# Working buffers of the SwiGLU helper, shared by the regular expert path and the conditional overflow path

A Trainium2 kernel in Tile, reviewed for correctness before it was run.

## The reference

~~~python
import math
import jax, jax.numpy as jnp
from jax import lax
import numpy as np
D_MODEL = 1024
BATCH = 1
SEQ = 256
DEPTH = 1
D_MIX = D_MODEL
ATT_WIDTH = D_MIX // 2
RET_WIDTH = D_MIX - ATT_WIDTH
ATT_HEADS = 8
ATT_KV_HEADS = 2
ATT_HEAD_DIM = ATT_WIDTH // ATT_HEADS
IDX_HEADS = 4
IDX_DIM = 64
TOPK_MAX = 256
Q_BLOCK = 128
RET_HEADS = 4
RET_HEAD_DIM = RET_WIDTH // RET_HEADS
RET_CHUNK = 128
ROPE_BASE = 10000.0
N_BUCKETS = 32
MAX_DISTANCE = 128
N_EXPERTS = 32
TOP_K = 4
D_FF = D_MODEL
SWIGLU_ALPHA = 1.702
SWIGLU_LIMIT = 7.0
MOE_BLOCK = 256
LN_EPS = 1e-5
DN_ALPHA = (2 * DEPTH) ** 0.25
DN_BETA = (8 * DEPTH) ** -0.25
IN_SPLITS = (ATT_WIDTH, ATT_KV_HEADS * ATT_HEAD_DIM, ATT_KV_HEADS * ATT_HEAD_DIM,
             IDX_HEADS * IDX_DIM, IDX_DIM, IDX_HEADS,
             RET_WIDTH, RET_WIDTH, RET_WIDTH, RET_WIDTH)
D_IN = sum(IN_SPLITS)
kernel_name = "dsa_retention_hybrid_moe_deepnorm"
def layer_norm(x, g, b):
    xf = x.astype(jnp.float32)
    mu = jnp.mean(xf, -1, keepdims=True)
    var = jnp.mean(jnp.square(xf - mu), -1, keepdims=True)
    return ((xf - mu) * lax.rsqrt(var + LN_EPS)).astype(x.dtype) * g + b
def head_norm(y):
    yf = y.astype(jnp.float32)
    mu = jnp.mean(yf, -1, keepdims=True)
    var = jnp.mean(jnp.square(yf - mu), -1, keepdims=True)
    return ((yf - mu) * lax.rsqrt(var + LN_EPS)).astype(y.dtype)
def t5_bucket(dist):
    max_exact = N_BUCKETS // 2
    n = jnp.maximum(dist, 0)
    nf = jnp.maximum(n, 1).astype(jnp.float32)
    large = max_exact + (jnp.log(nf / max_exact) / math.log(MAX_DISTANCE / max_exact)
                         * (N_BUCKETS - max_exact)).astype(jnp.int32)
    large = jnp.minimum(large, N_BUCKETS - 1)
    return jnp.where(n < max_exact, n, large)
def rotary(x):
    L, d = x.shape[1], x.shape[-1]
    inv = 1.0 / (ROPE_BASE ** (jnp.arange(0, d, 2, dtype=jnp.float32) / d))
    ang = jnp.arange(L, dtype=jnp.float32)[:, None] * inv[None, :]
    cos = jnp.cos(ang)[None, :, None, :]
    sin = jnp.sin(ang)[None, :, None, :]
    xf = x.astype(jnp.float32)
    x1, x2 = xf[..., : d // 2], xf[..., d // 2:]
    return jnp.concatenate([x1 * cos - x2 * sin, x1 * sin + x2 * cos], -1).astype(x.dtype)
def dsa_attention(q, k, v, q_idx, k_idx, w_idx, rel_bias):
    B, L = q.shape[0], q.shape[1]
    k_sel = min(TOPK_MAX, L // 4)
    nqb = L // Q_BLOCK
    rep = ATT_HEADS // ATT_KV_HEADS
    key_pos = jnp.arange(L, dtype=jnp.int32)
    b_ix = jnp.arange(B)[:, None, None]
    def blocks(a):
        return jnp.moveaxis(a.reshape(B, nqb, Q_BLOCK, *a.shape[2:]), 1, 0)
    def one_block(args):
        qb, qib, wb, tpos = args
        rel = jax.nn.relu(jnp.einsum('bthd,bsd->bths', qib, k_idx) * IDX_DIM ** -0.5)
        score = jnp.einsum('bths,bth->bts', rel, wb).astype(jnp.float32)
        causal = key_pos[None, :] <= tpos[:, None]
        score = jnp.where(causal[None], score, -jnp.inf)
        _, idx = lax.top_k(score, k_sel)
        ks = k[b_ix, idx]
        vs = v[b_ix, idx]
        qg = qb.reshape(B, Q_BLOCK, ATT_KV_HEADS, rep, ATT_HEAD_DIM)
        logits = jnp.einsum('btgrd,btkgd->btgrk', qg, ks).astype(jnp.float32) * ATT_HEAD_DIM ** -0.5
        dist = tpos[None, :, None] - idx
        bias = rel_bias[t5_bucket(dist)].reshape(B, Q_BLOCK, k_sel, ATT_KV_HEADS, rep)
        logits = logits + jnp.moveaxis(bias, 2, -1).astype(jnp.float32)
        valid = (dist >= 0)[:, :, None, None, :]
        logits = jnp.where(valid, logits, -jnp.inf)
        p = jax.nn.softmax(logits, axis=-1).astype(v.dtype)
        o = jnp.einsum('btgrk,btkgd->btgrd', p, vs)
        return o.reshape(B, Q_BLOCK, ATT_WIDTH)
    out = lax.map(one_block, (blocks(q), blocks(q_idx), blocks(w_idx),
                              key_pos.reshape(nqb, Q_BLOCK)))
    return jnp.moveaxis(out, 0, 1).reshape(B, L, ATT_WIDTH)
def retention(q, k, v):
    B, L, H, d = q.shape
    nc = L // RET_CHUNK
    log_g = jnp.log(1.0 - 2.0 ** (-5.0 - jnp.arange(H, dtype=jnp.float32)))
    i = jnp.arange(RET_CHUNK, dtype=jnp.float32)
    diff = i[:, None] - i[None, :]
    inner_decay = jnp.where(diff[None] >= 0,
                            jnp.exp(jnp.maximum(diff, 0.0)[None] * log_g[:, None, None]), 0.0)
    q_decay = jnp.exp((i[None, :] + 1.0) * log_g[:, None])[None, :, :, None]
    k_decay = jnp.exp((RET_CHUNK - 1.0 - i[None, :]) * log_g[:, None])[None, :, :, None]
    chunk_decay = jnp.exp(RET_CHUNK * log_g)[None, :, None, None]
    def to_chunks(a):
        return a.astype(jnp.float32).reshape(B, nc, RET_CHUNK, H, d).transpose(1, 0, 3, 2, 4)
    def step(state, inp):
        qi, ki, vi = inp
        attn = jnp.einsum('bhid,bhjd->bhij', qi, ki) * inner_decay[None]
        inner = jnp.einsum('bhij,bhjv->bhiv', attn, vi)
        cross = jnp.einsum('bhid,bhdv->bhiv', qi, state) * q_decay
        new_state = state * chunk_decay + jnp.einsum('bhjd,bhjv->bhdv', ki * k_decay, vi)
        return new_state, inner + cross
    state0 = jnp.zeros((B, H, d, d), jnp.float32)
    _, out = lax.scan(step, state0, (to_chunks(q), to_chunks(k), to_chunks(v)))
    return out.transpose(1, 0, 3, 2, 4).reshape(B, L, H, d).astype(q.dtype)
def hybrid_mixer(h, w_in, ret_norm_g, w_out, rel_bias):
    B, L, _ = h.shape
    proj = h @ w_in
    cuts = np.cumsum(IN_SPLITS)[:-1].tolist()
    q_a, k_a, v_a, q_i, k_i, w_i, q_r, k_r, v_r, g_r = jnp.split(proj, cuts, axis=-1)
    attn = dsa_attention(
        q_a.reshape(B, L, ATT_HEADS, ATT_HEAD_DIM),
        k_a.reshape(B, L, ATT_KV_HEADS, ATT_HEAD_DIM),
        v_a.reshape(B, L, ATT_KV_HEADS, ATT_HEAD_DIM),
        q_i.reshape(B, L, IDX_HEADS, IDX_DIM), k_i, w_i * IDX_HEADS ** -0.5, rel_bias)
    qr = rotary(q_r.reshape(B, L, RET_HEADS, RET_HEAD_DIM))
    kr = rotary(k_r.reshape(B, L, RET_HEADS, RET_HEAD_DIM)) * RET_HEAD_DIM ** -0.5
    ret = retention(qr, kr, v_r.reshape(B, L, RET_HEADS, RET_HEAD_DIM))
    ret = head_norm(ret).reshape(B, L, RET_WIDTH) * ret_norm_g
    ret = jax.nn.silu(g_r) * ret
    return jnp.concatenate([attn, ret], axis=-1) @ w_out
def clamped_swiglu(gu):
    g, u = gu[..., :D_FF], gu[..., D_FF:]
    g = jnp.minimum(g, SWIGLU_LIMIT)
    u = jnp.clip(u, -SWIGLU_LIMIT, SWIGLU_LIMIT)
    return (u + 1.0) * (g * jax.nn.sigmoid(g * SWIGLU_ALPHA))
def moe(h, w_router, b_router, w_gate_up, b_gate_up, w_down, b_down):
    B, L, D = h.shape
    N = B * L
    hf = h.reshape(N, D)
    logits = hf @ w_router + b_router
    top_val, top_idx = lax.top_k(logits, TOP_K)
    gates = jax.nn.softmax(top_val.astype(jnp.float32), axis=-1).astype(h.dtype)
    e_flat = top_idx.reshape(-1).astype(jnp.int32)
    tok_flat = jnp.arange(N * TOP_K, dtype=jnp.int32) // TOP_K
    g_flat = gates.reshape(-1)
    order = jnp.argsort(e_flat)
    e_sorted = e_flat[order]
    counts = jnp.zeros((N_EXPERTS,), jnp.int32).at[e_flat].add(1)
    starts = jnp.cumsum(counts) - counts
    padded = (counts + MOE_BLOCK - 1) // MOE_BLOCK * MOE_BLOCK
    pends = jnp.cumsum(padded)
    pstarts = pends - padded
    rank = jnp.arange(N * TOP_K, dtype=jnp.int32) - starts[e_sorted]
    dest = pstarts[e_sorted] + rank
    n_blocks = -(-(N * TOP_K) // MOE_BLOCK) + N_EXPERTS
    P = n_blocks * MOE_BLOCK
    row_tok = jnp.full((P,), N, jnp.int32).at[dest].set(tok_flat[order])
    row_gate = jnp.zeros((P,), h.dtype).at[dest].set(g_flat[order])
    block_start = jnp.arange(n_blocks, dtype=jnp.int32) * MOE_BLOCK
    block_exp = jnp.minimum(jnp.searchsorted(pends, block_start, side='right'),
                            N_EXPERTS - 1).astype(jnp.int32)
    def one_block(args):
        tok, gate, e = args
        xb = jnp.take(hf, tok, axis=0, mode='fill', fill_value=0)
        gu = xb @ w_gate_up[e] + b_gate_up[e]
        y = clamped_swiglu(gu) @ w_down[e] + b_down[e]
        return y * gate[:, None]
    ys = lax.map(one_block, (row_tok.reshape(n_blocks, MOE_BLOCK),
                             row_gate.reshape(n_blocks, MOE_BLOCK), block_exp))
    out = jnp.zeros((N, D), h.dtype).at[row_tok].add(ys.reshape(P, D), mode='drop')
    return out.reshape(B, L, D)
def setup_inputs(seed: int = 0) -> dict:
    key = jax.random.key(seed)
    ks = jax.random.split(key, 20)
    f32 = jnp.float32
    D = D_MODEL
    nrm = lambda k, s: jax.random.normal(k, s, f32)
    col_scale = np.ones((D_IN,), np.float32)
    offs = np.concatenate([[0], np.cumsum(IN_SPLITS)])
    for j in (2, 8):
        col_scale[offs[j]:offs[j + 1]] = DN_BETA
    w_in = nrm(ks[3], (DEPTH, D, D_IN)) * D ** -0.5 * jnp.asarray(col_scale)
    return {
        "x": nrm(ks[0], (BATCH, SEQ, D)),
        "c": nrm(ks[1], (BATCH, D)),
        "rel_bias": nrm(ks[2], (N_BUCKETS, ATT_HEADS)) * 0.5,
        "w_ada": nrm(ks[4], (DEPTH, D, 6 * D)) * D ** -0.5 * 0.2,
        "b_ada": nrm(ks[5], (DEPTH, 6 * D)) * 0.01,
        "w_in": w_in,
        "ret_norm_g": 1.0 + 0.05 * nrm(ks[6], (DEPTH, RET_WIDTH)),
        "w_out": nrm(ks[7], (DEPTH, D_MIX, D)) * D_MIX ** -0.5 * DN_BETA,
        "ln1_g": 1.0 + 0.05 * nrm(ks[8], (DEPTH, D)),
        "ln1_b": 0.01 * nrm(ks[9], (DEPTH, D)),
        "w_router": nrm(ks[10], (DEPTH, D, N_EXPERTS)) * D ** -0.5,
        "b_router": 0.01 * nrm(ks[11], (DEPTH, N_EXPERTS)),
        "w_gate_up": nrm(ks[12], (DEPTH, N_EXPERTS, D, 2 * D_FF)) * D ** -0.5 * DN_BETA,
        "b_gate_up": 0.01 * nrm(ks[13], (DEPTH, N_EXPERTS, 2 * D_FF)),
        "w_down": nrm(ks[14], (DEPTH, N_EXPERTS, D_FF, D)) * D_FF ** -0.5 * DN_BETA,
        "b_down": 0.01 * nrm(ks[15], (DEPTH, N_EXPERTS, D)),
        "ln2_g": 1.0 + 0.05 * nrm(ks[16], (DEPTH, D)),
        "ln2_b": 0.01 * nrm(ks[17], (DEPTH, D)),
    }
def reference(x, c, rel_bias, w_ada, b_ada, w_in, ret_norm_g, w_out, ln1_g, ln1_b,
              w_router, b_router, w_gate_up, b_gate_up, w_down, b_down, ln2_g, ln2_b):
    for l in range(DEPTH):
        mod = jax.nn.silu(c) @ w_ada[l] + b_ada[l]
        sh_a, sc_a, g_a, sh_f, sc_f, g_f = jnp.split(mod[:, None, :], 6, axis=-1)
        h = x * (1.0 + sc_a) + sh_a
        mix = hybrid_mixer(h, w_in[l], ret_norm_g[l], w_out[l], rel_bias)
        x = layer_norm(DN_ALPHA * x + (1.0 + g_a) * mix, ln1_g[l], ln1_b[l])
        h = x * (1.0 + sc_f) + sh_f
        ff = moe(h, w_router[l], b_router[l], w_gate_up[l], b_gate_up[l], w_down[l], b_down[l])
        x = layer_norm(DN_ALPHA * x + (1.0 + g_f) * ff, ln2_g[l], ln2_b[l])
    return x
_drawn_inputs = setup_inputs
def setup_inputs(seed=0):
    import zlib
    import numpy as np
    out = dict(_drawn_inputs(seed))
    spreads = {}
    factors = {'b_ada': 4.021,
     'ret_norm_g': 4.169,
     'ln1_b': 4.172,
     'b_router': 7.644,
     'b_gate_up': 25.749,
     'b_down': 8.0,
     'ln2_b': 5.761,
     'rel_bias': 2.757}
    for name, (base, spread) in spreads.items():
        noise = np.random.default_rng([zlib.crc32(name.encode()), seed]).standard_normal(out[name].shape)
        drawn = base * np.exp(spread * noise) if base else spread * noise
        out[name] = __import__('jax').numpy.asarray(drawn.astype(out[name].dtype))
    for name, factor in factors.items():
        out[name] = (out[name] * factor).astype(out[name].dtype)
    return out
~~~

## The kernel before

This version deadlocked:

~~~text
DeadlockException: Deadlock detected!
Tile sw_s_5947 (needed by I-5829, BassTileConditionalBlock from kernel.py::831) is waiting for a slot of tag 'act' of pool 'mk' (bufs=2); only 1 of that tag's slots is held (by act_5722), but this control-flow block can't start until as many are free as its body uses.
If the tiles on a line above must be live at the same time, raise bufs= for their tag or give some of them another tag.
  line 938, in kernel: with tile.TileContext(nc) as tc:
~~~

Parts that the change does not touch are left out, as marked.

~~~python
import math
from contextlib import ExitStack
import numpy as np
import concourse.bass as bass
import concourse.tile as tile
from concourse import mybir
F32 = mybir.dt.float32
F32R = mybir.dt.float32r
BF16 = mybir.dt.bfloat16
I32 = mybir.dt.int32
AF = mybir.ActivationFunctionType
OP = mybir.AluOpType
AX = mybir.AxisListType
SEQ, D, H = 256, 1024, 8
E, FF, CAP = 32, 1024, 64
NEG, PICKED, PAD = -1.0e30, -3.0e38, 3.0e38
ALPHA = 2.0 ** 0.25
EPS = 1e-5
RING = 6
MODS = 2
SPLIT = 192
ROUNDS = 19
def constants():
# ... lines 24 to 26 left out
    flip = ident[::-1].copy()
    below = (i[:, None] < i[None, :]).astype(f)
    acausal = np.where(i[None, :] > i[:, None], f(NEG), f(0))
    inv = (f(1.0) / (f(10000.0) ** (np.arange(0, 128, 2, dtype=f) / f(128)))).astype(f)
    ang = (np.arange(SEQ, dtype=f)[:, None] * inv[None, :]).astype(f).T
    cos = np.concatenate([np.cos(ang), np.cos(ang)]).astype(f)
    sin = np.concatenate([np.sin(ang), -np.sin(ang)]).astype(f)
# ... lines 34 to 49 left out
def layer(ctx, tc, t, out):
    nc = tc.nc
    V, A, G, T = nc.vector, nc.scalar, nc.gpsimd, nc.tensor
    keep = ctx.enter_context(tc.tile_pool(name="keep", bufs=1))
    ring = ctx.enter_context(tc.tile_pool(name="ring", bufs=RING))
    psum = ctx.enter_context(tc.tile_pool(name="psum", bufs=2, space=bass.MemoryType.PSUM))
    dram = ctx.enter_context(tc.tile_pool(name="dram", bufs=1, space=bass.MemoryType.DRAM))
    pre = ExitStack()
    wk = pre.enter_context(tc.tile_pool(name="wk", bufs=1))
    def ps(tag, shape=(128, 512), name=None):
        return psum.tile(list(shape), F32, name=name or "ps_" + tag, tag=tag, bufs=4 if tag == "g" else 2)
    def mm(o, l, r, start=True, stop=True):
        T.matmul(o, l, r, start=start, stop=stop)
    def sb(name, *shape, pool=None, dt=F32, bufs=1, tag=None):
        return (pool or wk).tile(list(shape), dt, name=name, tag=tag or name, bufs=bufs)
    load = nc.sync.dma_start
    small = A.dma_start
    def spare(name, i, dt=F32):
        return ring.tile([128, 2048], dt, name=name, tag=f"x{i}", bufs=1)
    def rtile():
        return ring.tile([128, 2048], F32, name="w", tag="w", bufs=RING)
# ... lines 71 to 97 left out
    cT = sb("cT", 128, 8, 32)
    V.tensor_copy(cT, pc[:, 0:8, None].to_broadcast([128, 8, 32]))
    mods, b_ada = {}, {}
    def mod_bias(part):
# ... lines 102 to 123 left out
    def bcast_row(dst, row, j, add):
        pb = ps("t", name="pb")
        mm(pb, ident[:, 32 * j:32 * j + 1].to_broadcast([128, 128]), row)
        V.tensor_scalar(dst, pb, add, None, op0=OP.add)
    mod_bias(0)
    pf = ps("t")
# ... lines 130 to 132 left out
    fd = dram.tile([8, 384], F32, name="fd")
# ... lines 134 to 184 left out
    sc1 = sb("sc1", 128, 8)
    V.tensor_scalar(sc1, ca[:, 2:4].rearrange("p a b -> p (a b)"), 1.0, None, op0=OP.add)
    hh = spare("hh", 0, F32R).rearrange("p (k t) -> p k t", k=8)
    hl = spare("hl", 1, F32R).rearrange("p (k t) -> p k t", k=8)
# ... lines 189 to 202 left out
    def split(w, views):
# ... lines 204 to 207 left out
        for src, dst in views:
            A.activation(dst(hi), src, AF.Copy)
            (G if i % 4 == 3 and i < 13 else V).tensor_tensor(dst(lo), src, dst(hi).bitcast(F32), op=OP.subtract)
        return hi, lo
    def w_in(c0, n):
# ... lines 213 to 260 left out
    wi = sb("wi", 128, 8)
    V.tensor_scalar(wi, pw[:, 0:8], 0.0625, None, op0=OP.mult)
    score = []
    for s in range(2):
# ... lines 265 to 308 left out
    def rotary(dst, c0, m):
        for b2 in range(2):
# ... lines 311 to 315 left out
            a = scr8[:, 1536:2048].rearrange("p (b c) -> p b c", b=2)
            V.tensor_mul(a, pr, cos[:, None, :].to_broadcast([128, 2, 256]))
            o = dst[:, 2 * b2:2 * b2 + 2]
            V.tensor_mul(o[0:64], pr[64:128], sin[64:128, None, :].to_broadcast([64, 2, 256]))
            V.tensor_mul(o[64:128], pr[0:64], sin[0:64, None, :].to_broadcast([64, 2, 256]))
            G.tensor_add(o, o, a)
        return dst
    pt_ = [m[:, 0:1536].rearrange("p (r c) -> p r c", r=4) for m in (scr9, scr10)]
    def softmax(s, r):
        n = 128 * (s + 1)
        for g in range(2):
            hs = slice(64 * g, 64 * g + 64)
            h = 4 * g + r
            bm = scr7[:, g].rearrange("p (b c) -> p b c", b=2)
            G.tensor_add(bm[:, :, 0:n], bias[:, h:h + 2, 256 - n:256], score[s][:, None, :].to_broadcast([128, 2, n]))
            pl = ps("g", (128, 2, 256), name="pl")
            for b in range(2):
# ... lines 333 to 342 left out
            for b in range(2):
                V.tensor_scalar(lg[:, b, 0:n], lg[:, b, 0:n], sm[:, b:b + 1], None, op0=OP.mult)
            pp = ps("t", (128, 2, 256), name="pp")
            for b in range(2):
                for k in range(s + 1):
                    T.transpose(pp[:, b, k * 128:(k + 1) * 128], lg[:, b, k * 128:(k + 1) * 128], ident)
            c0 = 0 if s == 0 else 128
            A.activation(pt_[g][:, r:r + 2, c0:c0 + n], pp[:, :, 0:n], AF.Copy)
    qrT = rotary(rot[:, 0], 1092, 0)
# ... lines 352 to 469 left out
    tmp8 = sb("tmp8", 128, 8)
    V.tensor_scalar(tmp8, cc.rearrange("p a b -> p (a b)"), 1.0, None, op0=OP.add)
    V.tensor_mul(ha, tmp8, lnc[:, 0:8])
    V.tensor_mul(hb, tmp8, lnc[:, 8:16])
    V.tensor_add(hb, hb, cb.rearrange("p a b -> p (a b)"))
    w_ha = sb("w_ha", 128, 8, E)
    V.tensor_tensor(w_ha, w_rt, ha[:, :, None].to_broadcast([128, 8, E]), op=OP.mult)
    def out_proj(ks, s, j):
        ss, js = slice(s * 128, (s + 1) * 128), slice(j * 512, (j + 1) * 512)
# ... lines 479 to 483 left out
    def out_all(k2):
        for s in range(2):
            for j in range(2):
                out_proj((2 * k2, 2 * k2 + 1), s, j)
    def split_wo(k2):
        wos.append(split(wo[k2], [(wo[k2], lambda d: d)]))
    pz = [[ps("g", name="pz") for _ in range(2)] for _ in range(2)]
    wos = []
    split_wo(0)
    split_wo(1)
    out_all(0)
    for h in (0, 2):
        pp = ps("t", (128, 2, 256), name="pp")
        for b in range(2):
            for s in range(2):
                T.transpose(pp[:, b, s * 128:(s + 1) * 128], rn[:, s, (h + b) * 128:(h + b + 1) * 128], ident)
        cat(4 + h, pp)
    split_wo(2)
    out_all(1)
    split_wo(3)
    out_all(2)
    part = sb("part", 128, 2, E)
    V.tensor_reduce(part[:, 0], w_ha.rearrange("p k e -> p e k"), axis=AX.X, op=OP.add)
    w_hb = sb("w_hb", 128, 8, E)
    V.tensor_tensor(w_hb, w_rt, hb[:, :, None].to_broadcast([128, 8, E]), op=OP.mult)
    V.tensor_reduce(part[:, 1], w_hb.rearrange("p k e -> p e k"), axis=AX.X, op=OP.add)
    pw = ps("s", (128, 2, 256), name="pw")
    mm(pw[:, 0, 0:E], ones, part[:, 0])
    mm(pw[:, 1, 0:E], ones, part[:, 1], True, False)
    mm(pw[:, 1, 0:E], ones[0:1, :], b_rt, False, True)
    sums = sb("sums", 128, 2, E)
    A.activation(sums, pw[:, :, 0:E], AF.Copy)
    lgt = sb("lgt", 128, 2, 36, pool=keep)
    G.memset(lgt[:, :, 0:4], PAD)
    top = sb("top", 128, 2, 8, pool=keep)
    rest = sb("rest", 128, 2, 36, pool=keep)
    msk = sb("msk", 128, 2, E, pool=keep)
    for s in range(2):
        st = sb("lst", 128, 2, 6, bufs=2)
        pr = ps("s")
        z = acc[:, s]
        for j in range(2):
            js = slice(j * 512, (j + 1) * 512)
            out_proj((6, 7), s, j)
            V.tensor_mul(z[:, js], pz[s][j], ga[:, js])
            V.scalar_tensor_tensor(z[:, js], xn[s][:, js], ALPHA, z[:, js], op0=OP.mult, op1=OP.add)
            pn = ps("t", (128, 4, 128), name="pn")
            for b in range(4):
                T.transpose(pn[:, b], z[:, j * 512 + b * 128:j * 512 + (b + 1) * 128], ident)
            zT = sb("zT", 128, 4, 128, bufs=2)
            A.activation(zT, pn, AF.Copy)
            V.bn_stats(st[:, j], z[:, js])
            for b in range(4):
                k = 4 * j + b
                mm(pr[:, 0:E], zT[:, b], w_ha[:, k], k == 0, k == 7)
        mv = sb("lmv", 128, 2, bufs=2)
        V.bn_aggr(mv, st)
        sd = sb("lsd", 128, 2, bufs=2)
        A.activation(sd[:, 0:1], mv[:, 1:2], AF.Sqrt, bias=epsc)
        V.reciprocal(sd[:, 0:1], sd[:, 0:1])
        V.tensor_scalar(sd[:, 1:2], mv[:, 0:1], -1.0, None, op0=OP.mult)
        lraw = sb("lraw", 128, E, bufs=2)
        V.scalar_tensor_tensor(lraw, sums[:, 0], sd[:, 1:2], pr[:, 0:E], op0=OP.mult, op1=OP.add)
        V.scalar_tensor_tensor(lgt[:, s, 4:36], lraw, sd[:, 0:1], sums[:, 1], op0=OP.mult, op1=OP.add)
        V.max(top[:, s], lgt[:, s])
        V.match_replace(rest[:, s], top[:, s], lgt[:, s], PICKED)
        V.tensor_scalar(msk[:, s], rest[:, s, 4:36], PICKED, None, op0=OP.is_equal)
        V.tensor_mul(sd[:, 1:2], sd[:, 0:1], sd[:, 1:2])
        A.activation(nh[:, s], z, AF.Identity, bias=sd[:, 1:2], scale=sd[:, 0:1])
        V.tensor_scalar(z, z, sd[:, 0:1], sd[:, 1:2], op0=OP.mult, op1=OP.add)
        nl.append(sb(f"nl{s}", 128, D, pool=keep, dt=F32R, tag=f"x{s}"))
        V.tensor_sub(nl[s], z, nh[:, s].bitcast(F32))
    prk = ps("s", (128, 2, 256), name="prk")
    mm(prk[:, 0, 0:E], below, msk[:, 0])
    mm(prk[:, 1, 0:E], ones, msk[:, 0], True, False)
    mm(prk[:, 1, 0:E], below, msk[:, 1], False, True)
    rk = sb("rk", 128, 2, E, pool=keep)
    V.scalar_tensor_tensor(rk, prk[:, :, 0:E], 1.0, msk, op0=OP.add, op1=OP.mult)
    gate = sb("gate", 128, 2, E, pool=keep)
    def finish_routing():
        nv0 = sb("nv0", 128, 2, pool=keep)
        den = sb("den", 128, 2, pool=keep)
        V.tensor_scalar(nv0, top[:, :, 4], -1.0, None, op0=OP.mult)
        for s in range(2):
            A.activation(gate[:, s], lgt[:, s, 4:36], AF.Exp, bias=nv0[:, s:s + 1], scale=1.0)
            V.scalar_tensor_tensor(gate[:, s], gate[:, s], 1.0, msk[:, s], op0=OP.mult, op1=OP.mult,
                                   accum_out=den[:, s:s + 1])
        V.reciprocal(den, den)
        for s in range(2):
            V.tensor_scalar(gate[:, s], gate[:, s], den[:, s:s + 1], None, op0=OP.mult)
        V.tensor_copy(ghl[:, :, :, 0], gate)
        V.tensor_sub(ghl[:, :, :, 1], gate, ghl[:, :, :, 0].bitcast(F32))
        V.scalar_tensor_tensor(late, rk, float(CAP) + 0.5, gate, op0=OP.is_gt, op1=OP.mult)
        small(out=late_d.rearrange("(s p) e -> p s e", p=128), in_=late)
        most = sb("most", 128, 1, pool=keep)
        V.tensor_reduce(most, rk, axis=AX.XY, op=OP.max)
        pm = ps("s")
        T.transpose(pm[0:1, 0:128], most, ident)
        V.tensor_reduce(most[0:1], pm[0:1, 0:128], axis=AX.X, op=OP.max)
        V.tensor_scalar(over, most[0:1], float(CAP) + 0.5, None, op0=OP.is_gt)
    ghl = sb("ghl", 128, 2, E, 2, pool=keep, dt=F32R)
    late = sb("late", 128, 2, E, pool=keep)
    late_d = dram.tile([256, E], F32, name="late_d")
    over = sb("over", 1, 1, pool=keep, dt=I32)
    gf = sb("gf", 128, D, pool=keep)
    pre.close()
    mk = ctx.enter_context(tc.tile_pool(name="mk", bufs=2))
    def half_row(r, i, j, scale):
        pb = ps("s", name="pb")
        mm(pb, ident[64:72, 64 + 2 * i + j:65 + 2 * i + j].to_broadcast([8, 128]), rows_[64:72])
        A.activation(r[:, j * 512:(j + 1) * 512], pb, AF.Copy, scale=scale)
    def residual():
        g = mk.tile([128, D], F32, name="ln1g", tag="y", bufs=1)
        b = mk.tile([128, D], F32, name="ln1b", tag="yh", bufs=1)
        for j in range(2):
            half_row(g, 0, j, ALPHA)
            half_row(b, 1, j, ALPHA)
        for s in range(2):
            G.tensor_mul(acc[:, s], acc[:, s], g)
            G.tensor_add(acc[:, s], acc[:, s], b)
    nslot = [0]
    def slot():
        i = nslot[0]
        nslot[0] += 1
        order = ("w", "w", 0, 1, 8, 7, "w", "w", 9, 6, 10, "w", "w", 2, 3, 4, 5)
        if i < ROUNDS * len(order):
            x = order[i % len(order)]
        else:
            x = [x for x in order if x != 10][(i - ROUNDS * len(order)) % (len(order) - 1)]
        return rtile() if x == "w" else spare("w", x)
    def load_up(e):
        ws = []
        for k in range(8):
            w = slot()
            load(out=w, in_=t["w_gate_up"][0, e, k * 128:(k + 1) * 128, :])
            ws.append(w)
        return ws
    def load_down(e):
        ws = []
        for i in range(4):
            w = slot().rearrange("p (j c) -> p j c", j=2)
            load(out=w, in_=down_rows(e, i))
            ws.append(w)
        return ws
    def load_down_last(e):
        ws = [slot().rearrange("p (j c) -> p j c", j=2) for _ in range(4)]
        for c in range(2):
            cs = slice(c * 512, (c + 1) * 512)
            for i in range(4):
                for js in ((slice(0, 1), slice(1, 2)) if c == 1 and i == 3 else (slice(0, 2),)):
                    load(out=ws[i][:, js, cs], in_=down_rows(e, i)[:, js, cs])
        return ws
    def down_rows(e, i):
        return t["w_down"][0, e, i * 256:(i + 1) * 256, :].rearrange("(p j) c -> p j c", j=2)
    def dispatch(quad):
        e = 4 * quad
        oh = mk.tile([128, 2, 4, CAP], F32R, name="oh", bufs=1)
        for s in range(2):
            V.tensor_tensor(oh[:, s], slots[:, None, :].to_broadcast([128, 4, CAP]),
                            rk[:, s, e:e + 4, None].to_broadcast([128, 4, CAP]), op=OP.is_equal)
        xes = [mk.tile([128, 8, 128], F32, name="xe", bufs=3) for _ in range(2)]
        for b2 in range(0, 8, 2):
            pg = ps("t", (128, 2, 256), name="pg")
            for b in range(2):
                i = b2 + b
                for s in range(2):
                    for n in (nh[:, s], nl[s]):
                        mm(pg[:, b], n[:, i * 128:(i + 1) * 128], oh[:, s].rearrange("p e c -> p (e c)"),
                           s == 0 and n is not nl[s], s == 1 and n is nl[s])
            for b in range(2):
                i = b2 + b
                for h, xe in enumerate(xes):
                    src = pg[:, b, 128 * h:128 * h + 128]
                    if h == 0:
                        V.tensor_scalar(xe[:, i], src, ha[:, i:i + 1], hb[:, i:i + 1], op0=OP.mult, op1=OP.add)
                    else:
                        A.activation(xe[:, i], src, AF.Identity, bias=hb[:, i:i + 1], scale=ha[:, i:i + 1])
        return xes, oh
    def weigh(quad, oh):
        e = 4 * quad
        ohTs, gss = [], []
        for h in range(2):
            po = ps("t", name="pohT")
            for s in range(2):
                T.transpose(po[:, s * 128:(s + 1) * 128], oh[:, s, 2 * h:2 * h + 2].rearrange("p e c -> p (e c)")
                            .bitcast(F32), ident)
            for s in range(2):
                mm(po[:, 256:260], oh[:, s, 2 * h:2 * h + 2].rearrange("p e c -> p (e c)"),
                   ghl[:, s, e + 2 * h:e + 2 * h + 2].rearrange("p e c -> p (e c)"), s == 0, s == 1)
            ohT = mk.tile([128, 256], F32R, name="ohT", bufs=3)
            A.activation(ohT, po[:, 0:256], AF.Copy)
            gs = mk.tile([128, 1], F32, name="gs", bufs=3)
            for o in range(2):
                p_ = slice(64 * o, 64 * o + 64)
                V.tensor_reduce(gs[p_], po[p_, 256 + 2 * o:258 + 2 * o], axis=AX.X, op=OP.add)
            ohTs.append(ohT)
            gss.append(gs)
        return ohTs, gss
    def swiglu(act, pg, pu):
        g = mk.tile([128, 512], F32, name="sw_g")
        s = mk.tile([128, 512], F32, name="sw_s", tag="act") if act is None else act
        u = mk.tile([128, 512], F32, name="sw_u", bufs=1)
        V.tensor_scalar(g, pg, 7.0, None, op0=OP.min)
        A.activation(s, g, AF.Sigmoid, scale=1.702)
        V.tensor_scalar(u, pu, 7.0, -7.0, op0=OP.min, op1=OP.max)
        V.tensor_mul(g, g, s)
        act = u if act is None else act
        V.scalar_tensor_tensor(act, u, 1.0, g, op0=OP.add, op1=OP.mult)
        return act
    def up(e, xe, ws):
        pg, pu = ps("g", name="pgate"), ps("g", name="pup")
        x0 = (e % 2) * CAP
        for q, p_ in ((0, pg), (2, pu)):
            for c in range(2):
                r = (4 * e + q + c) % 32
                mm(p_[64 * c:64 * c + 64], pick[:, r:r + 1].to_broadcast([96, CAP]), b_gu[e // 8], True, False)
        for k in range(8):
            w = ws[k]
            for q, p_ in ((0, pg), (2, pu)):
                for c in range(2):
                    mm(p_[64 * c:64 * c + 64], xe[:, k, x0:x0 + CAP], w[:, (q + c) * 512:(q + c + 1) * 512],
                       False, k == 7)
        act = mk.tile([128, 512], F32, name="act")
        swiglu(act, pg, pu)
        return act
    def act_t(act, aT):
        pa = ps("t", (128, 4, 128), name="pact")
        for i in range(2):
            for j in range(2):
                T.transpose(pa[:, 2 * i + j], act[:, 256 * i + j:256 * i + j + 255:2], ident)
        A.activation(aT, pa, AF.Copy)
        return aT
    def down_bias(py, e):
        for c in range(2):
            r = (2 * e + c) % 32
            mm(py[64 * c:64 * c + 64], pick[:, r:r + 1].to_broadcast([96, CAP]), b_dn[e // 16], True, False)
    def down_part(py, aT, w, i):
        for j in range(2):
            a = aT[:, 2 * (i % 2) + j, 64 * (i // 2):64 * (i // 2) + 64]
            for c in range(2):
                mm(py[64 * c:64 * c + 64], a, w[:, j, c * 512:(c + 1) * 512], False, i == 3 and j == 1)
    def down_out(py, e, y):
        o = (e % 2) * CAP
        for c in range(2):
            V.tensor_mul(y[o:o + CAP, c], py[64 * c:64 * c + 64], gf[64 * c:64 * c + 64, c * 512:(c + 1) * 512])
    def down(e, act, y, ws):
        aT = act_t(act, mk.tile([128, 4, 128], F32, name="aT"))
        py = ps("s", name="py")
        down_bias(py, e)
        for i in range(4):
            down_part(py, aT, ws[i], i)
        down_out(py, e, y)
    def parts(y, gs):
        yh = mk.tile([128, 2, 512], F32R, name="yh", bufs=1)
        yl = mk.tile([128, 2, 512], F32R, name="yl", bufs=1)
        A.activation(yh, y, AF.Copy, scale=gs)
        V.scalar_tensor_tensor(yl, y, gs, yh.bitcast(F32), op0=OP.mult, op1=OP.subtract)
        return yh, yl
    def scatter(y, op):
        ohT, gs = op
        yh, yl = parts(y, gs)
        for s in range(2):
            for c in range(2):
                p_ = ps("s", name="psc")
                mm(p_, ohT[:, s * 128:(s + 1) * 128], yh[:, c], True, False)
                mm(p_, ohT[:, s * 128:(s + 1) * 128], yl[:, c], False, True)
                o = acc[:, s, c * 512:(c + 1) * 512]
                V.tensor_add(o, o, p_)
    def overflow():
        with tc.For_i(0, E) as e:
            bgd = rows_[96:102]
            nc.sync.dma_start(out=bgd[0:4], in_=t["b_gate_up"][0, bass.ds(e, 1), :].rearrange("e (a b) -> (e a) b", b=512))
            nc.sync.dma_start(out=bgd[4:6], in_=t["b_down"][0, bass.ds(e, 1), :].rearrange("e (a b) -> (e a) b", b=512))
            gc = mk.tile([128, 2], F32, name="ov_gc", bufs=1)
            nc.sync.dma_start(out=gc, in_=late_d.rearrange("(s p) e -> p s e", p=128)[:, :, bass.ds(e, 1)]
                              .rearrange("p s e -> p (s e)"))
            for s in range(2):
                h2T = mk.tile([128, 8, 128], F32, name="h2T", tag="y", bufs=1)
                wt = mk.tile([128, 2, 512], F32, name="ov_w", tag="yl", bufs=1)
                for b4 in range(0, 8, 4):
                    pn = ps("t", (128, 4, 128), name="pn")
                    for b in range(4):
                        i = b4 + b
                        mm(pn[:, b], nh[:, s, i * 128:(i + 1) * 128], ident_r, True, False)
                        mm(pn[:, b], nl[s][:, i * 128:(i + 1) * 128], ident_r, False, True)
                        V.tensor_scalar(h2T[:, i], pn[:, b], ha[:, i:i + 1], hb[:, i:i + 1], op0=OP.mult, op1=OP.add)
                p4 = [ps("g", name="ov_p") for _ in range(4)]
                for k in range(8):
                    for q in range(4):
                        w = wt[:, q % 2]
                        nc.sync.dma_start(out=w, in_=t["w_gate_up"][0, bass.ds(e, 1), k * 128:(k + 1) * 128,
                                                                    q * 512:(q + 1) * 512].rearrange("e p c -> p (e c)"))
                        mm(p4[q], h2T[:, k], w, k == 0, False)
                for q in range(4):
                    mm(p4[q], ident[96:102, 96 + q:97 + q].to_broadcast([6, 128]), bgd, False, True)
                acts = [swiglu(None, p4[c], p4[2 + c]) for c in range(2)]
                for c in range(2):
                    act_t(acts[c], acts[c].rearrange("p (i c) -> p i c", i=4))
                py = [ps("s", name="py") for _ in range(2)]
                for i in range(4):
                    for j in range(2):
                        a = acts[i // 2][:, 128 * (2 * (i % 2) + j):128 * (2 * (i % 2) + j) + 128]
                        for c in range(2):
                            w = wt[:, c]
                            nc.sync.dma_start(out=w, in_=t["w_down"][0, bass.ds(e, 1), i * 256:(i + 1) * 256,
                                                                     c * 512:(c + 1) * 512]
                                              .rearrange("e (p j) c -> p (e j) c", j=2)[:, j])
                            mm(py[c], a, w, i == 0 and j == 0, False)
                for c in range(2):
                    mm(py[c], ident[96:102, 100 + c:101 + c].to_broadcast([6, 128]), bgd, False, True)
                    tm = mk.tile([128, 512], F32, name="sw_g")
                    V.tensor_mul(tm, py[c], gf[:, c * 512:(c + 1) * 512])
                    o = acc[:, s, c * 512:(c + 1) * 512]
                    V.scalar_tensor_tensor(o, tm, gc[:, s:s + 1], o, op0=OP.mult, op1=OP.add)
    xes, oh = dispatch(0)
    for j in range(2):
        bcast_row(gf[:, j * 512:(j + 1) * 512], rowc, 2 + j, 1.0)
    finish_routing()
    ohTs, gss = weigh(0, oh)
    acts = {}
    for e in range(E - 1):
        if e == E - 4:
            ln2 = spare("ln2", 10).rearrange("p (i c) -> p i c", i=2)
            g2, b2 = ln2[:, 0], ln2[:, 1]
            for i in range(4):
                half_row(ln2[:, i // 2], 2 + i // 2, i % 2, 1.0)
        wu = load_up(e)
        wd = load_down(e - 1) if e else None
        h = e // 2 % 2
        acts[e] = up(e, xes[h], wu), (ohTs[h], gss[h])
        if e == 0:
            residual()
        if e % 4 == 3:
            xes, oh = dispatch(e // 4 + 1)
            ohTs, gss = weigh(e // 4 + 1, oh)
        if e:
            a, op = acts.pop(e - 1)
            if e % 2 == 1:
                y = mk.tile([128, 2, 512], F32, name="y", bufs=1)
            down(e - 1, a, y, wd)
            if e % 2 == 0:
                scatter(y, op)
    wu = load_up(E - 1)
    wd = load_down(E - 2)
    wl = load_down_last(E - 1)
    act, (ohT, gs) = acts.pop(E - 2)
    r = nc.values_load(over[0:1, 0:1], min_val=0, max_val=1)
    with tc.If(r > 0):
        overflow()
    y = mk.tile([128, 2, 512], F32, name="y", bufs=1)
    yh = mk.tile([128, 2, 512], F32R, name="yh", bufs=1)
    yl = mk.tile([128, 2, 512], F32R, name="yl", bufs=1)
    ctx.enter_context(tc.manual_schedule())
    st = [mk.tile([128, 2, 6], F32, name="fst") for _ in range(2)]
    mv = mk.tile([128, 2, 2], F32, name="fmv")
    sd = mk.tile([128, 2, 2], F32, name="fsd")
    qs = [slice(64 * q, 64 * q + 64) for q in range(2)]
    halves = [slice(0, 512), slice(512, 1024)]
    def quarter(c, q):
        return slice(c * 512 + q * 256, c * 512 + q * 256 + 256)
    def last_bias(c):
        py = ps("s", name="py")
        for q in range(2):
            mm(py[qs[q], 0:256], ident[0:2, c:c + 1].to_broadcast([2, CAP]), rows_[0:2, quarter(0, q)], True, False)
        return py
    def last_part(c, i):
        for j in range(2):
            for q in range(2):
                mm(pl[c][qs[q], 0:256], aT[1][:, 2 * (i % 2) + j, 64 * (i // 2):64 * (i // 2) + 64],
                   wl[i][:, j, quarter(c, q)], False, i == 3 and j == 1)
    def last_out(c):
        for q in range(2):
            V.tensor_mul(y[CAP:, c, quarter(0, q)], pl[c][qs[q], 0:256], gf[qs[q], quarter(c, q)])
        A.activation(yh[:, c], y[:, c], AF.Copy, scale=gs)
        V.scalar_tensor_tensor(yl[:, c], y[:, c], gs, yh[:, c].bitcast(F32), op0=OP.mult, op1=OP.subtract)
    p1 = [None, None]
    def x1(s, c):
        return p1[s] if c else acc[:, s, halves[0]]
    def x1_acc(s):
        p1[s] = ps("g", name="p1")
        mm(p1[s], ident, acc[:, s, halves[1]], True, False)
    def x1_scatter(s, c):
        p_ = p1[s] if c else ps("g", name="p0")
        for y_ in (yh, yl):
            mm(p_, ohT[:, s * 128:(s + 1) * 128], y_[:, c], not c and y_ is yh, y_ is yl)
        if not c:
            V.tensor_add(x1(s, 0), x1(s, 0), p_)
        V.bn_stats(st[s][:, c], x1(s, c))
    def norm(s, c, lo=0, hi=512):
        o, cs = acc[:, s, c * 512 + lo:c * 512 + hi], slice(c * 512 + lo, c * 512 + hi)
        V.scalar_tensor_tensor(o, x1(s, c)[:, lo:hi], mv[:, s, 0:1], g2[:, cs], op0=OP.subtract, op1=OP.mult)
        V.scalar_tensor_tensor(o, o, sd[:, s, 0:1], b2[:, cs], op0=OP.mult, op1=OP.add)
    def norm_pool(s, c, lo=0, hi=512):
        o, cs = acc[:, s, c * 512 + lo:c * 512 + hi], slice(c * 512 + lo, c * 512 + hi)
        A.activation(o, x1(s, c)[:, lo:hi], AF.Identity, bias=sd[:, s, 1:2], scale=sd[:, s, 0:1])
        G.tensor_mul(o, o, g2[:, cs])
        G.tensor_add(o, o, b2[:, cs])
    def spread(s):
        V.reciprocal(sd[:, s, 0:1], sd[:, s, 0:1])
        V.scalar_tensor_tensor(sd[:, s, 1:2], mv[:, s, 0:1], -1.0, sd[:, s, 0:1], op0=OP.mult, op1=OP.mult)
    def store(s, c, queue):
        queue.dma_start(out=out[0, s * 128:(s + 1) * 128, halves[c]], in_=acc[:, s, halves[c]])
    aT = [mk.tile([128, 4, 128], F32, name="aT") for _ in range(2)]
    act_t(act, aT[0])
    act = up(E - 1, xes[1], wu)
    py = ps("s", name="py")
    down_bias(py, E - 2)
    for i in range(4):
        down_part(py, aT[0], wd[i], i)
        if i == 0:
            act_t(act, aT[1])
        elif i < 3:
            x1_acc(i - 1)
# ... lines 897 to 926 left out
_INS = ["x", "c", "rel_bias", "w_ada", "b_ada", "w_in", "ret_norm_g", "w_out", "ln1_g", "ln1_b", "w_router",
        "b_router", "w_gate_up", "b_gate_up", "w_down", "b_down", "ln2_g", "ln2_b"]
def kernel(**inputs):
# ... lines 930 to 934 left out
    aps = {n[3:]: nc.dram_tensor(n, a.shape, mybir.dt.from_np(a.dtype), kind="ExternalInput").ap()
           for n, a in arrays.items()}
    out = nc.dram_tensor("out_0", (1, SEQ, D), F32, kind="ExternalOutput").ap()
# ... lines 938 to 943 left out
~~~

## The change

The SwiGLU helper should serve both the regular expert path, which passes in its own `act` tile, and the overflow path, which passes `None`. When no tile is given, the helper now allocates one tile named `act`, uses it first for the sigmoid and then for the result, as the regular path already does. `sw_u` becomes pure scratch that ends with the call, and the separate `sw_s` tile goes away. This is meant to free the slots that kept the overflow block from being scheduled.

~~~diff
--- before.py
+++ after.py
@@ -680,15 +680,15 @@
             gss.append(gs)
         return ohTs, gss
     def swiglu(act, pg, pu):
         g = mk.tile([128, 512], F32, name="sw_g")
-        s = mk.tile([128, 512], F32, name="sw_s", tag="act") if act is None else act
+        act = mk.tile([128, 512], F32, name="act") if act is None else act
+        s = act
         u = mk.tile([128, 512], F32, name="sw_u", bufs=1)
         V.tensor_scalar(g, pg, 7.0, None, op0=OP.min)
         A.activation(s, g, AF.Sigmoid, scale=1.702)
         V.tensor_scalar(u, pu, 7.0, -7.0, op0=OP.min, op1=OP.max)
         V.tensor_mul(g, g, s)
-        act = u if act is None else act
         V.scalar_tensor_tensor(act, u, 1.0, g, op0=OP.add, op1=OP.mult)
         return act
     def up(e, xe, ws):
         pg, pu = ps("g", name="pgate"), ps("g", name="pup")
~~~

## The check

The check is the build for the chip, then a run in the instruction-level simulator with its race detector on. The run must end, and the outputs must be finite and agree with the reference within bounds. The ways it can end:

A. it passes
B. a data race: two accesses to the same memory (SBUF, PSUM or DRAM) that nothing orders, a PSUM bank conflict among them
C. a semaphore race: a wait that different increments can meet, or an increment or clear that is not ordered with a wait and can change what the wait sees
D. deadlock or hang: instructions wait on each other for ever, whether the build finds the cycle, the simulator stops, or the run times out
E. NaN or inf turns up in an output or on the way
F. wrong values: finite, but they differ from the reference by more than the check allows
G. a read of memory that was never written or still holds another tile's data, or an access out of bounds
H. the build refuses the kernel: no space, an operand or instruction that the hardware rules do not allow, or a check of the builder such as low-precision accumulation
I. the chip stops the program with an error

## The review, before the run

**Slots of tag `act` in pool `mk` (most doubtful).** The pool is opened with `tc.tile_pool(name="mk", bufs=2)`, and `name="act"` sets no `bufs` of its own, so the tag has two slots.

- The main loop ends at e = 30 = E-2, where `up` allocates `act`. After the loop comes `act, (ohT, gs) = acts.pop(E - 2)`.
- The first reader of that tile is `act_t(act, aT[0])`. It is written after `with tc.If(r > 0): overflow()` and after `tc.manual_schedule()` is entered. The tile is therefore live across the whole conditional block, so one slot is held and one is free.
- Inside the block, `acts = [swiglu(None, p4[c], p4[2 + c]) for c in range(2)]` now makes two `act` tiles. Both are read later: by `act_t(acts[c], ...)`, which transposes each in place, and by the down matmuls through `acts[i // 2]`. In code order neither is released before the other is written.
- The demand is 1 outside plus 2 inside, which is 3 against 2 slots.

The earlier error names this same tag, holder and block: only one slot is held, by `act_5722`, but the block cannot start until as many are free as its body uses. Before the change the body used two `act` slots through `sw_s`. After it, the body uses two through `act`, with longer lifetimes. Neither `bufs` nor the tag changed, and the reader of the E-2 tile did not move.

Could the scheduler run `act_t(act, aT[0])` ahead of the block and free the slot? The old run had the same freedom and still stopped with `act_5722` held. The edit leaves the order around the block untouched.

**`sw_u`, bufs=1.** Previously `act = u` returned two `sw_u` tiles that had to live together in one slot, which was a second cycle waiting inside the body. The change does cure that: `u` is last read by `V.scalar_tensor_tensor(act, u, 1.0, g, ...)`, so the second call can take the slot.

**`sw_g`, bufs=2.** Each `g` dies at the end of its call, and `tm` under the same name is used and dropped for each c. This is safe.

**Tags `y`, `yl`, `ov_gc`.** The block uses one slot of each. The `y` made at e = 29 is consumed by `scatter` at e = 30, and its `yl` dies there as well. The new `y`, `yh` and `yl` are allocated after the block. `ohT` and `gs` stay held across the block, but the block does not use them.

**PSUM.** Tags g (4), t (2) and s (2) fill eight one-bank slots, which matches the eight banks the Trainium skill's PSUM page gives. Per trip of `s` the block uses four `ov_p`, two `py` and the `pn` and `pact` tiles. The earlier gate and up tiles are already consumed, and the old report lists no PSUM tag.

**Aliasing and numerics.** With `s = act`, the order is sigmoid into `act`, `V.tensor_mul(g, g, s)`, then the overwrite with (u+1)·g. The tracked dependencies order the read before the write. On the regular path `s` was already the caller's `act`, so its values do not change.

**Hardware rules and initialisation.** Shapes and dtypes are as before: 128×512 F32. `act` is fully written by the activation before any read. At most one PSUM operand enters each vector instruction.

**Semaphores.** No manual waits or increments are added.

The place that deserves the least trust is the `act` tile of expert E-2, held over the `If` while the block asks for both slots. A different tag for the overflow tiles, or transposing the E-2 activation before the block, would remove the conflict. Neither of these is in the change.

Chances: A 3%, B 0.5%, C 0.5%, D 94%, E 0.3%, F 0.7%, G 0.3%, H 0.6%, I 0.1%.

Forecast: D

## The result

The version deadlocked.

~~~text
DeadlockException: Deadlock detected!
Tile act_5947 (needed by I-5829, BassTileConditionalBlock from kernel.py::831) is waiting for a slot of tag 'act' (without tag= or offset=, a tile's tag is its name) of pool 'mk' (bufs=2); only 1 of that tag's slots is held (by act_5722), but this control-flow block can't start until as many are free as its body uses.
If the tiles on a line above must be live at the same time, raise bufs= for their tag or give some of them another tag.
  line 938, in kernel: with tile.TileContext(nc) as tc:
~~~

## The repair

A later version passed the same check. Against the failing version:

~~~diff
--- before.py
+++ after.py
@@ -675,19 +675,18 @@
             gs = mk.tile([128, 1], F32, name="gs", bufs=3)
             for o in range(2):
                 p_ = slice(64 * o, 64 * o + 64)
                 V.tensor_reduce(gs[p_], po[p_, 256 + 2 * o:258 + 2 * o], axis=AX.X, op=OP.add)
             ohTs.append(ohT)
             gss.append(gs)
         return ohTs, gss
     def swiglu(act, pg, pu):
         g = mk.tile([128, 512], F32, name="sw_g")
-        act = mk.tile([128, 512], F32, name="act") if act is None else act
         s = act
         u = mk.tile([128, 512], F32, name="sw_u", bufs=1)
         V.tensor_scalar(g, pg, 7.0, None, op0=OP.min)
         A.activation(s, g, AF.Sigmoid, scale=1.702)
         V.tensor_scalar(u, pu, 7.0, -7.0, op0=OP.min, op1=OP.max)
         V.tensor_mul(g, g, s)
         V.scalar_tensor_tensor(act, u, 1.0, g, op0=OP.add, op1=OP.mult)
         return act
     def up(e, xe, ws):
@@ -770,19 +769,20 @@
                 p4 = [ps("g", name="ov_p") for _ in range(4)]
                 for k in range(8):
                     for q in range(4):
                         w = wt[:, q % 2]
                         nc.sync.dma_start(out=w, in_=t["w_gate_up"][0, bass.ds(e, 1), k * 128:(k + 1) * 128,
                                                                     q * 512:(q + 1) * 512].rearrange("e p c -> p (e c)"))
                         mm(p4[q], h2T[:, k], w, k == 0, False)
                 for q in range(4):
                     mm(p4[q], ident[96:102, 96 + q:97 + q].to_broadcast([6, 128]), bgd, False, True)
-                acts = [swiglu(None, p4[c], p4[2 + c]) for c in range(2)]
+                ov_a = mk.tile([128, 2, 512], F32, name="ov_a", tag="yh", bufs=1)
+                acts = [swiglu(ov_a[:, c], p4[c], p4[2 + c]) for c in range(2)]
                 for c in range(2):
                     act_t(acts[c], acts[c].rearrange("p (i c) -> p i c", i=4))
                 py = [ps("s", name="py") for _ in range(2)]
                 for i in range(4):
                     for j in range(2):
                         a = acts[i // 2][:, 128 * (2 * (i % 2) + j):128 * (2 * (i % 2) + j) + 128]
                         for c in range(2):
                             w = wt[:, c]
                             nc.sync.dma_start(out=w, in_=t["w_down"][0, bass.ds(e, 1), i * 256:(i + 1) * 256,
~~~

## Which parts matter

Each of these was run through the same check:

- only the part of the repair at lines 779 to 779 (from `acts = [swiglu(None, p4[c], p4[2 + c]) for c in range(2)]`) of the failing version: passed the check

## Why

The fault is a count of slots for tag `act` in pool `mk`, taken across a conditional block. The pool is opened with `mk = ctx.enter_context(tc.tile_pool(name="mk", bufs=2))`, and `act = mk.tile([128, 512], F32, name="act")` in `up` sets no `bufs`, so the tag has two slots.

In code order there are three points:

- **Holder, before the block.** The loop `for e in range(E - 1)` calls `up` for e = 0 to 30. Each `act` of e = 0 to 29 is read by `down(e - 1, a, y, wd)` in the following trip, all of it before the block. Only the tile of e = 30 is carried out, by `act, (ohT, gs) = acts.pop(E - 2)`. By elimination that is the tile still held, which the tool calls `act_5722`.
- **Waiter, the block.** `with tc.If(r > 0): overflow()` follows. Its body runs `acts = [swiglu(None, p4[c], p4[2 + c]) for c in range(2)]`. With `None`, the changed helper reaches `act = mk.tile([128, 512], F32, name="act") if act is None else act`. Both results are read by the later `act_t` calls and the down matmuls, so in code order their lives overlap; the body makes two tiles of the tag in each trip of `s` and uses both slots.
- **Release, after the block.** The reader that would end the holder's life, `act_t(act, aT[0])`, is written after the block and after `ctx.enter_context(tc.manual_schedule())`.

So the block waits for a slot held by the tile of e = 30, and that tile is freed only by an instruction written behind the block. One slot is held, one is free and two are needed. The tool states this rule: "this control-flow block can't start until as many are free as its body uses". The runtime value of `r` does not matter, because the refusal comes while the kernel is built.

The change could not move this count. Before it, the body took two `act` slots through `name="sw_s", tag="act"`; after it, through `name="act"`. The two messages name the same block, `I-5829`, and the same holder. The waiting tile's name differs, `sw_s_5947` against `act_5947`, and the second message adds a remark that a tile without `tag=` takes its name as its tag. The change did shorten the life of `sw_u`, but that was not the tag on which the build stopped.

The run of parts decides the repair. The part at line 779 alone passed. It allocates `ov_a = mk.tile([128, 2, 512], F32, name="ov_a", tag="yh", bufs=1)` and passes `ov_a[:, c]` to `swiglu`, so the block asks for no `act` slot. The borrowed slot is free at that point. The last `yh` before the block is made by `scatter` at e = 30 and read by that call's matmuls, and the next `yh` tile is declared after the block. `ov_a` is as large as `yh` (128 by 2 by 512 four-byte elements). One is live per trip of `s`, which fits one slot.

This is a cure, since the demand of three against two is gone. The other hunk, which deletes the `mk.tile(...) if act is None` line from `swiglu`, is cleanup: every caller now passes a tile, so that line never allocates. That hunk alone was not run, and neither was `bufs=3` for the tag.

Two things are not settled. The semantics of `manual_schedule` are not printed, so what exactly keeps `act_t(act, aT[0])` behind the block is inferred from the code order and the message. Nothing printed shows whether the check's data makes `r` positive, so the passing run may not have exercised the overflow arithmetic.

## On a chip

No harm on a chip follows from this version, because the build stops with `DeadlockException` at the `TileContext` and produces no program to load. This rests on the tool message; nothing shown describes a chip run.

## The review in hindsight

The forecast was right, and the deciding step was the count: "The demand is 1 outside plus 2 inside, which is 3 against 2 slots." It was backed by comparing the change with the earlier message. The body used two slots of the tag before and after, and neither `bufs`, the tag nor the position of `act_t(act, aT[0])` moved.

One of the two remedies it listed, a different tag for the overflow tiles, is what the repair does. The other was not run.

One statement went further than the evidence. The review called the old `sw_u` use "a second cycle waiting inside the body" as if established. The lifetimes in code order suggest it, since `act = u` gave a tag of one slot two tiles whose lives overlap, but the readers of the first tile do not use the second, and no run reported that tag. It did not affect the forecast.

## What to carry to other kernels

When a tile is allocated before a conditional block and last read after it, subtract its slot from the tag's `bufs` and compare the rest with what the block's body uses. Renaming a tile or merging two tiles inside the body changes nothing if they keep the same tag and the same count. If the deadlock message names a tag, a holder and a block, check that the change alters the number of slots, the body's demand on that tag, the holder's own tag, or the place of the holder's last reader. A tag whose tiles are all finished before the block and next declared after it is a candidate to lend its slot, as `yh` did here; check also the tile's size and how many such tiles the body keeps live.
